# A change to a kernel

A Trainium2 kernel in Tile for eight cores. Each change is traced through the code before it is run; then its result is given, and at the end why.

## The inputs

From the reference program:

~~~python
D_MODEL = 1024
BATCH = 1
SEQ = 256
DEPTH = 2
CHUNK = 64
EPS = 1e-6
HG_HEADS = 4
HG_DK = 128
HG_DV = 128
HG_WIDTH = HG_HEADS * HG_DV
SW_HEADS = 8
KV_HEADS = 2
GROUP = SW_HEADS // KV_HEADS
HEAD_DIM = 64
SW_WIDTH = SW_HEADS * HEAD_DIM
KV_WIDTH = KV_HEADS * HEAD_DIM
WINDOW = 128
W_CHUNKS = WINDOW // CHUNK
IN_WIDTH = 4 * HG_WIDTH + SW_WIDTH + 2 * KV_WIDTH + 2 * D_MODEL
D_FF = 3584
N_EXPERTS = 8
TOP_K = 2
N_DENSE = (DEPTH + 1) // 2
N_MOE = DEPTH // 2
PLE_DIM = 256
kernel_name = "hybrid_hgrn2_swa_moe_trunk"
_drawn_inputs = setup_float32
def setup_float32(seed: int = 0) -> dict:
    key = jax.random.key(0)
    ks = jax.random.split(key, 24)
    f32 = jnp.float32
    def nrm(k, shape, fan_in):
        return jax.random.normal(k, shape, f32) * fan_in ** -0.5
    def gain(k, shape):
        return 1.0 + 0.02 * jax.random.normal(k, shape, f32)
    return {
        "x": jax.random.normal(ks[0], (BATCH, SEQ, D_MODEL), f32),
        "p": jax.random.normal(ks[1], (DEPTH, BATCH, SEQ, PLE_DIM), f32),
        "lb_logits": jax.random.normal(ks[2], (DEPTH, HG_WIDTH), f32),
        "g_mix": gain(ks[3], (DEPTH, D_MODEL)),
        "w_in": nrm(ks[4], (DEPTH, D_MODEL, IN_WIDTH), D_MODEL),
        "q_norm": gain(ks[5], (DEPTH, HEAD_DIM)),
        "k_norm": gain(ks[6], (DEPTH, HEAD_DIM)),
        "sinks": 0.5 * jax.random.normal(ks[7], (DEPTH, SW_HEADS), f32),
        "hgrn_norm": gain(ks[8], (DEPTH, HG_WIDTH)),
        "w_pa": nrm(ks[9], (DEPTH, HG_WIDTH, D_MODEL), HG_WIDTH),
        "w_pb": nrm(ks[10], (DEPTH, SW_WIDTH, D_MODEL), SW_WIDTH),
        "w_o": nrm(ks[11], (DEPTH, D_MODEL, D_MODEL), D_MODEL),
        "g_ffn": gain(ks[12], (DEPTH, D_MODEL)),
        "w_dense_gate": nrm(ks[13], (N_DENSE, D_MODEL, D_FF), D_MODEL),
        "w_dense_up": nrm(ks[14], (N_DENSE, D_MODEL, D_FF), D_MODEL),
        "w_dense_down": nrm(ks[15], (N_DENSE, D_FF, D_MODEL), D_FF),
        "w_router": nrm(ks[16], (N_MOE, D_MODEL, N_EXPERTS), D_MODEL),
        "w_moe_gate": nrm(ks[17], (N_MOE, N_EXPERTS, D_MODEL, D_FF), D_MODEL),
        "w_moe_up": nrm(ks[18], (N_MOE, N_EXPERTS, D_MODEL, D_FF), D_MODEL),
        "w_moe_down": nrm(ks[19], (N_MOE, N_EXPERTS, D_FF, D_MODEL), D_FF),
        "g_ple": gain(ks[20], (DEPTH, D_MODEL)),
        "w_ple_gate": nrm(ks[21], (DEPTH, D_MODEL, D_MODEL), D_MODEL),
        "w_ple_up": nrm(ks[22], (DEPTH, PLE_DIM, D_MODEL), PLE_DIM),
    }
def setup_float32(seed=0):
    import zlib
    import numpy as np
    out = dict(_drawn_inputs(seed))
    spreads = {}
    factors = {'q_norm': 6.389, 'k_norm': 3.697, 'sinks': 8.0, 'g_ple': 8.0}
    for name, (base, spread) in spreads.items():
        noise = np.random.default_rng([zlib.crc32(name.encode()), seed]).standard_normal(out[name].shape)
        drawn = base * np.exp(spread * noise) if base else spread * noise
        out[name] = __import__('jax').numpy.asarray(drawn.astype(out[name].dtype))
    for name, factor in factors.items():
        out[name] = (out[name] * factor).astype(out[name].dtype)
    return out
def setup_inputs():
    return {k: jnp.asarray(v).astype(jnp.bfloat16) for k, v in setup_float32(0).items()}
~~~

## The kernel

This version passes the check below. Parts that the changes do not touch are left out, as marked.

~~~python
from concourse import mybir
import concourse.bass as bass
A = mybir.AluOpType
AF = mybir.ActivationFunctionType
AX = mybir.AxisListType
BF = mybir.dt.bfloat16
F16 = mybir.dt.float16
F32 = mybir.dt.float32
G8 = [list(range(8))]
ALL = ("core_a", "core_b", "hbm")
HEAD = ("core_a", "core_b")
EPS = 1e-6
CAP = 88
MORE = (256 - CAP + 1) // 2
RING = 27
DEPTH_Q = 6
NSEM = 20
def input_shard_spec():
    return {
        "lb_logits": (None, HEAD),
        "sinks": (None, ALL),
        "hgrn_norm": (None, HEAD),
# ... lines 23 to 37 left out
def kernel(tc, ins, outs):
    nc = tc.nc
    V, S, P, T, Y = nc.vector, nc.scalar, nc.gpsimd, nc.tensor, nc.sync
# ... lines 41 to 45 left out
    with ExitStack() as es:
# ... lines 47 to 51 left out
        tmp = es.enter_context(tc.sbuf_pool(name="tmp", bufs=1))
        psp = es.enter_context(tc.psum_pool(name="psp", bufs=8))
        def ps(dt=F32):
            return psp.tile([128, 512 if dt == F32 else 1024], dt, tag="ps", name="ps")
# ... lines 56 to 58 left out
        SYNC = mybir.DependencyInfo(mybir.DependencyClass.Sync, mybir.DependencyReason.DATA)
        def ins_of(i):
            return getattr(i, "ins", i)
        def load(out, in_):
            inst = ins_of(Y.dma_start(out=out, in_=in_))
            if hold[0] is not None:
                tc.add_manual_dep(inst, hold[0].name, SYNC, reason="gate")
            elif len(paced) >= DEPTH_Q:
                tc.add_manual_dep(inst, paced[-DEPTH_Q].name, SYNC, reason="pace")
            paced.append(inst)
            return inst
        def later(t, fn):
            pending.append((t, fn))
        small = []
        def stream(gate, us, extra=0):
            hold[0] = ins_of(gate)
            for _ in range(extra):
                small.pop(0)()
            while pending and us > 0:
                t, fn = pending.pop(0)
                fn()
                us -= t
        NOSYNC = mybir.DependencyInfo(mybir.DependencyClass.NoSync, mybir.DependencyReason.DATA)
        bank_last = {}
        def after(i, prev):
            tc.add_manual_dep(ins_of(i), ins_of(prev).name, NOSYNC, reason="order")
            return i
        def in_bank_order(out, i):
            prev = bank_last.get(out.tensor.name)
            if prev is not None:
                after(i, prev)
            bank_last[out.tensor.name] = i
            return i
        def mm(out, lhsT, rhs, start, stop):
            return in_bank_order(out, T.matmul(out, lhsT, rhs, start=start, stop=stop))
        def tr(out, in_, ident):
            return in_bank_order(out, T.transpose(out, in_, ident))
        def chunk():
            return ring.tile([128, 2048], BF, tag="ring", name="ring")
        pbuf = cst.tile([128, 2048], F16, name="pbuf")
        xt = act.tile([128, 28 * CAP], BF, tag="ma", name="xt")[:, 0:2048].rearrange("p (t f) -> p t f", t=2)
        Y.dma_start(out=xt[:, 0, :], in_=ins["x"][0, 0:128, :])
        Y.dma_start(out=xt[:, 1, :], in_=ins["x"][0, 128:256, :])
        misc = cst.tile([128, 512], F16, name="misc")
        grow = cst.tile([16, 128], BF, name="grow")
        S.dma_start(out=grow[:], in_=ins["g_mix"][:, :].rearrange("l (k f) -> (l k) f", f=128))
        grow2 = cst.tile([8, 128], BF, name="grow2")
        crev, tri, ones16, id16 = (misc[:, i * 128:(i + 1) * 128] for i in range(4))
# ... lines 107 to 110 left out
        idf = cst.tile([128, 128], F32, name="idf")
        idb = cst.tile([128, 128], BF, name="idb")
        idbi = V.tensor_copy(idb[:], id16)
        onesb = cst.tile([128, 1], BF, name="onesb")
        V.memset(onesb[:], 1.0)
        mhalf = cst.tile([128, 4], F32, name="mhalf")
        V.memset(mhalf[:], -0.5)
        halves = cst.tile([128, 2], F32, name="halves")
        V.memset(halves[:, 0:1], 0.0)
        V.memset(halves[:, 1:2], 1.0)
        epsc = cst.tile([128, 1], F32, name="epsc")
        V.memset(epsc[:], EPS)
        wz = cst.tile([128, 512], F16, name="wz")
        V.memset(wz[:], 0.0)
        dummy = cst.tile([128, 1], F32, name="dummy")
        S.activation(dummy[:], epsc[:], AF.Softplus)
        flag = cst.tile([128, 1], F32, name="flag")
        V.tensor_copy(flag[:], halves[:, bass.ds(half, 1)])
        row = cst.tile([1, 2, 256], BF, name="row")
        snr = cst.tile([1, 2], BF, name="snr")
        onerow = cst.tile([1, 128], BF, name="onerow")
        V.memset(onerow[:], 1.0)
        onerf = cst.tile([1, 128], F32, name="onerf")
        V.memset(onerf[:], 1.0)
        W = [dict(), dict()]
        def load_win(l, between=None, between2=None):
            w = ins["w_in"][l].rearrange("(k p) f -> p k f", p=128)
            d = W[l]
            def sec(nm, width):
                c = chunk()
                d["_" + nm] = c[:, 0:8 * width].rearrange("p (k f) -> p k f", k=8)
                d[nm] = c[:].rearrange("p (k s f) -> p k s f", k=8, s=2) if width == 256 else d["_" + nm]
            def put(nm, a, b, reg, off):
                load(d["_" + nm][:, :, a:b], w[:, :, bass.ds(reg + off, b - a)])
            r = [lambda: (sec("fi", 256), put("fi", 0, 128, head * 128, 512)),
# ... lines 146 to 158 left out
        def load_small(l):
            d = W[l]
            pap = ins["w_pa"][l].rearrange("(k p) f -> p k f", p=128)
            pbp = ins["w_pb"][l].rearrange("(k p) f -> p k f", p=64)
            wop = ins["w_o"][l].rearrange("(p k) f -> p k f", p=128)
            def new(nm, n):
                d[nm] = wsm.tile([128, n, 128], BF, tag=nm, name=f"{nm}{l}")
            return [lambda: (new("pa", 4), load(d["pa"][:], pap)),
                    lambda: (new("pb", 8), load(d["pb"][0:64], pbp)),
                    lambda: (new("wo", 8), load(d["wo"][:], wop))]
        def load_ple(l):
            d = W[l]
            def new(nm, shape):
                d[nm] = wsm.tile([128] + shape, BF, tag=nm, name=f"{nm}{l}")
            return [lambda: (new("p", [2, 256]), load(d["p"][:], ins["p"][l, 0].rearrange("(t p) f -> p t f", p=128))),
                    lambda: (new("pu", [2, 128]), load(d["pu"][:], ins["w_ple_up"][l].rearrange("(p k) f -> p k f", p=128))),
                    lambda: (new("pg", [8, 128]), load(d["pg"][:], ins["w_ple_gate"][l].rearrange("(p k) f -> p k f", p=128)))]
        cmat = cst.tile([128, 1024], F16, name="cmat")
        mask = cst.tile([128, 1024], F16, name="mask")
        wr_b = cst.tile([128, 8], BF, name="wr_b")
        halft = cst.tile([128, 128], F16, name="halft")
        V.memset(halft[:], 0.5)
        V.memset(mask[:], 0.0)
        def half_of(t, lv, side):
            n, h = 1 << lv, 64 >> lv
            return t.rearrange("p (n s j) -> p s j n", n=n, s=2)[:, side]
        def select(out, in_, lv, sn, sj, base, cm):
            n, h = 1 << lv, 64 >> lv
            pat = [p for p in ([sj, h], [sn, n]) if p[1] > 1] if (h > 1 or n > 1) else [[0, 1]]
            if h == 1:
                out, in_ = out[:, 0, :], in_[:, 0, :]
            if n == 1:
                out, in_ = out[:, :, 0], in_[:, :, 0]
            return P.affine_select(out=out, in_=in_, pattern=pat, compare_op=A.is_ge, fill=0.0, base=base, channel_multiplier=cm)
        def decay_consts(lv):
            h = 64 >> lv
            cl = cmat[:, lv * 128:(lv + 1) * 128]
            select(half_of(cl, lv, 1), half_of(tri, lv, 1), lv, -2 * h, 0, -h, 1)
            select(half_of(cl, lv, 0), half_of(crev, lv, 0), lv, 2 * h, 0, h - 1, -1)
        def mask_consts(lv, prev):
            h = 64 >> lv
            u = half_of(mask[:, lv * 128:(lv + 1) * 128], lv, 1)
            after(select(u, half_of(halft[:], lv, 1), lv, -2 * h, 0, 0, 1), prev)
            select(u, u, lv, 2 * h, 0, h - 1, -1)
# ... lines 203 to 205 left out
        def tiny_loads(prev):
            def pq(out, in_):
                return after(P.dma_start(out=out, in_=in_), prev)
            for nm, s in (("q_norm", 0), ("k_norm", 1)):
                pq(row[0:1, 0, :].rearrange("o (l s d) -> o l s d", l=2, s=2)[:, :, s, :], ins[nm][:, :].unsqueeze(0))
            pq(snr[:], ins["sinks"][:, :].rearrange("l o -> o l"))
            for i, nm in enumerate(("g_ffn", "g_ple", "hgrn_norm", "lb_logits")):
                i = pq(grow2[2 * i:2 * i + 2, :], ins[nm][:, :])
            for lv in range(4):
                mask_consts(lv, i)
        def tiny_loads2(prev):
            for lv in range(4, 7):
                mask_consts(lv, prev)
            i = after(P.tensor_scalar(mask[:, 896:1024], id16, 0.5, None, A.mult), prev)
            after(P.dma_start(out=wr_b[:], in_=ins["w_router"][0]), i)
            after(P.dma_start(out=row[0:1, 1, :].rearrange("o (l f) -> o l f", l=2), in_=ins["lb_logits"][:, :].unsqueeze(0)), i)
# ... lines 222 to 226 left out
        fu = [chunk(), chunk()]
        def load_ff(nm, tl, i):
            src = ins[nm][0].rearrange("(k p) f -> p k f", p=128)
            load(tl[i][:, 0:1792].rearrange("p (k f) -> p k f", k=4), src[:, 4 * i:4 * i + 4, :])
        def load_fd(i):
            load(fd[i][0:112, :].rearrange("p (k f) -> p k f", k=2),
                 ins["w_dense_down"][0].rearrange("(k p) f -> p k f", p=112)[:, 2 * i:2 * i + 2, :])
# ... lines 234 to 250 left out
        def moe_chunk(lst, src, kk):
            c = chunk()
            load(c[:].rearrange("p (k f) -> p k f", k=kk), src)
            lst.append(c)
# ... lines 255 to 261 left out
        def last_down():
            c = chunk()
            for i in range(2):
                load(c[:, i * 1024:(i + 1) * 1024], dsrc[:, 26 + i, :])
            md.append(c)
# ... lines 267 to 269 left out
        xb = [cst.tile([128, 2048], F16, name=f"xb{i}") for i in range(3)]
        sgs = [cst.tile([128, 8, 2], F32, name=f"sgs{i}") for i in range(4)]
        sgm = cst.tile([128, 8, 18], F32, name="sgm")
# ... lines 273 to 275 left out
        def next_buf():
            turn[0] += 1
            return xb[(turn[0] - 1) % 3][:].rearrange("p (r f) -> p r f", r=8)
        SPREAD = "R (p k) f -> S (R p) k f"
        def send(out, in_, pat="R p f -> S p R f", a2a=False):
            r = free_sems.pop(0)
            inc = cc.remote_dma_broadcast_einops(out, in_, remote_sem=r, **({"rearrange": pat} if a2a else {"repeat": pat}), **({"sizes": {"k": 8}} if pat == SPREAD else {}))
            cc.wait_inc(r, inc, acquire=[out])
        def keep_warm(dep, n, prev=None):
            wps = ps()
            for _ in range(n):
                i = mm(wps[:], dep, wz[:], start=True, stop=True)
                if prev is not None:
                    after(i, prev)
        keep_warm(wz[:, 0:128], 6)
        gcol = cst.tile([128, 24], F32, name="gcol")
        lnlb = cst.tile([128, 128], F32, name="lnlb")
        qkg = cst.tile([128, 2, 2, 64], F32, name="qkg")
        snk = cst.tile([128, 2], F32, name="snk")
        wr = cst.tile([128, 8], F32, name="wr")
        ssq = act.tile([128, 2], F32, name="ssq0")
        sqk = tmp.tile([128, 1024], F16, tag="Dq", name="sqk", bufs=1)
        for tt in range(2):
            sqi = S.activation(sqk[:], xt[:, tt, :], AF.Square, accum_out=ssq[:, tt:tt + 1])
        pow_last = [None]
        def rstd_of(ssq_ap, n, width, nm):
            r2 = act.tile([128, 4], F32, tag="rt" + nm, name="rt" + nm)
            pow_last[0] = P.tensor_tensor(r2[:, 0:width], ssq_ap, mhalf[:, 0:width], A.pow)
            return ssq_ap, r2
        def token_diag(rt, prev=None):
            dg = tmp.tile([128, 2, 128], F16, tag="dg", name="dg")
            for tt in range(2):
                i = V.tensor_scalar(dg[:, tt, :], id16, rt[:, tt:tt + 1], 32.0, A.mult, A.mult)
                if prev is not None:
                    after(i, prev)
            return dg
        def token_bcast(dg):
            bp = ps()
            mm(bp[:, 0:256], ones16, dg[:].rearrange("p t f -> p (t f)"), start=True, stop=True)
            return bp
        def to_rb(bp, prev=None):
            rb = tmp.tile([128, 256], F32, tag="rb", name="rb")
            i = V.tensor_copy(rb[:], bp[:, 0:256])
            if prev is not None:
                after(i, prev)
            return rb
        gcol2 = cst.tile([128, 8], F32, name="gcol2")
        gfh = cst.tile([128, 2], F32, name="gfh")
        gmix1 = cst.tile([128, 1], F32, name="gmix1")
        kab = cst.tile([128, 2, 2], F32, name="kab")
        ghalf = cst.tile([128, 2], F32, name="ghalf")
        def qk_consts(prev):
            bp2 = ps()
            mm(bp2[:, 0:256], onerow[:], row[0:1, 0, :], start=True, stop=True)
            mm(bp2[:, 256:258], onerow[:], snr[:], start=True, stop=True)
            bv = bp2[:, 0:256].rearrange("p (l s d) -> p l s d", l=2, s=2)
            after(V.tensor_scalar(qkg[:, :, 0, :], bv[:, :, 0, :], 0.125, None, A.mult), prev)
            after(V.tensor_copy(qkg[:, :, 1, :], bv[:, :, 1, :]), prev)
            after(V.tensor_copy(snk[:], bp2[:, 256:258]), prev)
            after(V.tensor_copy(idf[:], id16), prev)
        def gain_consts(prev, pe_prev):
            gps2 = ps(BF)
            after(tr(gps2[:, 0:8], grow2[:, :], idb[0:8, 0:8]), pe_prev)
            after(V.tensor_copy(gcol2[:], gps2[:, 0:8]), prev)
            V.tensor_scalar(ghalf[:], gcol2[:, 4:6], -0.5 * 128 ** 0.5, None, A.mult)
            V.tensor_scalar(gfh[:], gcol2[:, 0:2], 0.5, None, A.mult)
            after(V.tensor_copy(gmix1[:], gcol[:, bass.ds(pid + 8, 1)]), prev)
        xsl = tmp.tile([128, 2, 128], BF, tag="xsl", name="xsl")
        hT = gat.tile([128, 8, 256], F16, tag="hT", name="hT")
# ... lines 345 to 347 left out
        for tt in range(2):
            for k in range(8):
                i = tr(xps[k // 2][:, k % 2 * 256 + tt * 128:k % 2 * 256 + tt * 128 + 128], xt[:, tt, k * 128:(k + 1) * 128], idb[:])
                if prev is not None:
                    after(i, prev)
                prev = i
# ... lines 354 to 356 left out
        for k in range(8):
            src = xps[k // 2][:, k % 2 * 256:k % 2 * 256 + 256]
            if k // 2 == 3:
                S.activation(hT[:, k, :], src, AF.Copy, scale=gcol[:, k:k + 1])
            else:
                V.tensor_scalar(hT[:, k, :], src, gcol[:, k:k + 1], None, A.mult)
        def own_half(hT):
            hown = gat.tile([128, 8, 128], F16, tag="hown", name="hown")
            V.tensor_copy(hown[:, 0:4, :], hT[:, 0:4, bass.ds(half * 128, 128)])
            i = V.tensor_copy(hown[:, 4:8, :], hT[:, 4:8, bass.ds(half * 128, 128)])
            return hown, i
        hown0, hoi = own_half(hT)
        after(V.tensor_scalar(ssq[:], ssq[:], 1024 * EPS, None, A.add), gci)
        V.memset(kab[:, 0, 0:1], -0.5)
        V.memset(kab[:, 0, 1:2], 0.5)
        ms, rt = rstd_of(ssq[:], 1024, 2, "x")
        tiny_loads(pow_last[0])
        scl = (ms, rt, token_diag(rt, hoi))
        after(V.tensor_copy(xsl[:], xt[:, :, bass.ds(pid * 128, 128)]), gci)
        pt = ps(BF)
        for tt in range(2):
            lt = after(tr(pt[:, tt * 128:(tt + 1) * 128], xsl[:, tt, :], idb[:]), prev)
        keep_warm(wz[:, 0:128], 3, lt)
        xs = act.tile([128, 256], F32, tag="xr", name="xs0", bufs=3)
        after(V.tensor_copy(xs[:], pt[:, 0:256]), hoi)
        def ple_up(l):
# ... lines 383 to 386 left out
            pT = tmp.tile([128, 512], BF, tag="pT", name="pT")
            V.tensor_copy(pT[:], pt[:, 0:512])
            pp = ps()
            for kk in range(2):
                if l == 0:
                    mm(pp[:, 0:256], W[l]["pu"][:, kk, :], pT[:, kk * 256:(kk + 1) * 256], start=kk == 0, stop=kk == 1)
            if l == 1:
                for tt in range(2):
                    for kk in range(2):
                        mm(pp[:, tt * 128:(tt + 1) * 128], pT[:, kk * 256 + tt * 128:kk * 256 + tt * 128 + 128], W[l]["pu"][:, kk, :], start=kk == 0, stop=kk == 1)
            pu = act.tile([128, 256], F32, tag="pu", name=f"pu{l}")
            V.tensor_scalar(pu[:], pp[:, 0:256], 0.5, None, A.mult)
            return pu
        st_done = [None]
        def stats_payload(x_sl, width, nm, hxf=None, xs_=1.0):
            sq = tmp.tile([128, 256], BF, tag="sq", name="sq")
            sqi = S.activation(sq[:], x_sl, AF.Square, scale=xs_)
            if nm == "mix1":
                after(S.activation(lnlb[:], lnlb[:], AF.Softplus), sqi)
            sp = ps()
            for tt in range(2):
                mm(sp[:, tt * width:tt * width + 1], sq[:, tt * 128:(tt + 1) * 128], onesb[:, 0:1], start=True, stop=True)
                if width > 1:
                    mm(sp[:, tt * width + 1:tt * width + 9], hxf[:, tt * 128:(tt + 1) * 128], wr[:], start=True, stop=True)
            st = act.tile([128, 2 * width], F32, name="st" + nm)
            if width == 1:
                st_done[0] = V.tensor_scalar(st[:], sp[:, 0:2], 128 * EPS, None, A.add)
            else:
                stv, spv = (a.rearrange("p (t c) -> p t c", t=2) for a in (st[:], sp[:, 0:2 * width]))
                V.tensor_scalar(stv[:, :, 0:1], spv[:, :, 0:1], 128 * EPS, None, A.add)
                st_done[0] = V.tensor_copy(stv[:, :, 1:], spv[:, :, 1:])
            return st
        def norm_gather(x_sl, gc, nm, nload, nwarm=8, data_first=False, xs_=1.0, diag=True, pat="R p f -> S p R f"):
            pay = act.tile([128, 256], F16, tag="pay", name="pay" + nm, bufs=4)
            done = V.tensor_scalar(pay[:], x_sl, gc, None, A.mult)
            hg = next_buf()
            sg = sgs.pop(0)
            if data_first:
                send(hg, pay[:], pat)
            st = stats_payload(x_sl, 1, nm, xs_=xs_)
            send(sg[:], st[:])
            if not data_first:
                send(hg, pay[:], pat)
            stream(st_done[0], nload)
            keep_warm(pay[:, 0:128], nwarm)
            s2 = act.tile([128, 2], F32, name="s2" + nm)
            V.tensor_reduce(s2[:], sg[:].rearrange("p r c -> p c r"), AX.X, A.add)
            ms, rt = rstd_of(s2[:], 1024, 2, "x")
            return hg, (ms, rt, token_diag(rt) if diag else None)
        def mixer(l, hT, scl, nl, hl, hown=None):
            w = W[l]
            ms, rt, dg = scl
            nrt = tmp.tile([128, 5], F32, tag="nrt", name="nrt")
            rown = nrt[:, 2:3]
            V.tensor_copy(rown, rt[:, bass.ds(half, 1)])
            V.tensor_scalar(nrt[:, 0:1], rown, -32.0, None, A.mult)
            V.tensor_scalar(nrt[:, 1:2], rt[:, 0:1], -32.0, None, A.mult)
            V.tensor_scalar(nrt[:, 3:5], rt[:, 0:2], 32.0, None, A.mult)
            if hown is None:
                hown, _ = own_half(hT)
            fiw = w["fi"].rearrange("p k s f -> p k (s f)")
            fps = ps()
            for t in (0, 1) if l == 0 else (1, 0):
                for k in range(8):
                    mm(fps[:, t * 256:t * 256 + 256], hown[:, k, :] if t == 0 else hT[:, k, 0:128], fiw[:, k, :], start=k == 0, stop=k == 7)
            fv = fps[:].rearrange("p (t s f) -> p t s f", t=2, s=2)
            lf = tmp.tile([128, 2, 128], F16, tag="lf", name="lf")
            iv = tmp.tile([128, 2, 128], F16, tag="iv", name="iv")
            if l == 0:
                for t in range(2):
                    sl = S.activation(lf[:, t, :], fv[:, t, 0, :], AF.Softplus, scale=nrt[:, t:t + 1])
            else:
                zb = tmp.tile([128, 2, 128], F32, tag="zb", name="zb")
                l1 = tmp.tile([128, 2, 128], F32, tag="l1", name="l1")
                for t in (1, 0):
                    V.scalar_tensor_tensor(zb[:, t, :], fv[:, t, 0, :], nrt[:, t:t + 1], lnlb[:], A.mult, A.subtract)
                    S.activation(l1[:, t, :], fv[:, t, 0, :], AF.Softplus, scale=nrt[:, t:t + 1])
                for t in (1, 0):
                    sl = S.activation(zb[:, t, :], zb[:, t, :], AF.Softplus)
                    V.tensor_tensor(lf[:, t, :], l1[:, t, :], zb[:, t, :], A.subtract)
            sps = ps()
            for tt in range(2):
                for k in range(8):
                    mm(sps[:, tt * 192:tt * 192 + 192], hT[:, k, tt * 128:(tt + 1) * 128], w["sw"][:, k, :], start=k == 0, stop=k == 7)
            qk = sps[:, 0:384].rearrange("p (t c) -> p t c", t=2)[:, :, 0:128]
            sq2 = tmp.tile([128, 2, 128], F32, tag="sq2", name="sq2")
            sqi = after(S.activation(sq2[:], qk, AF.Square), sl)
            bp = token_bcast(dg)
            qps = ps()
# ... lines 476 to 478 left out
            D = tmp.tile([128, 8, 128], F16, tag="D", name="D", bufs=1)
            eps_ = []
            for b in range(2):
                ep = ps()
                epl = after(mm(ep[:], lf[:, 0, :], cmat[:, b * 512:(b + 1) * 512], start=True, stop=True), qpl)
                eps_.append(ep)
            gp = ps()
            gate_mm = lambda sl: [mm(gp[:, s * 256:(s + 1) * 256], w["gt"][:, k, s, :], hT[:, k, :], start=k == 0, stop=k == 7) for s in sl for k in range(8)]
            rbo = tmp.tile([128, 128], F32, tag="rbo", name="rbo")
            rboi = V.tensor_copy(rbo[:], bp[:, bass.ds(half * 128, 128)])
            zq = tmp.tile([128, 3, 128], F32, tag="zq", name="zq")
            zqi = V.tensor_tensor(zq[:], qps[:, 0:384].rearrange("p (a f) -> p a f", a=3), rbo[:].unsqueeze(1).broadcast_to([128, 3, 128]), A.mult)
            th = tmp.tile([128, 3, 128], F32, tag="sg", name="sg", bufs=1)
            tht = after(S.activation(th[:], zq[:], AF.Tanh, scale=0.5), sqi)
            for b in range(2):
                tht = after(S.activation(D[:, b * 4:b * 4 + 4, :].rearrange("p a f -> p (a f)"), eps_[b][:], AF.Exp, scale=-1.0), tht)
            for t in range(2):
                tht = after(S.activation(iv[:, t, :], fv[:, t, 1, :], AF.Copy, scale=nrt[:, t:t + 1]), tht)
            if l == 0:
                qk_consts(zqi)
            rp = ps()
            after(mm(rp[:, 0:128], crev, lf[:, 1, :], start=True, stop=True), epl)
            kd = tmp.tile([128, 128], F32, tag="kd", name="kd")
            tht = after(S.activation(kd[:], rp[:, 0:128], AF.Exp, scale=-1.0), tht)
            kp = tmp.tile([128, 128], F32, tag="kp", name="kp")
            after(S.activation(kp[:], lf[:, 1, :], AF.Exp, scale=-1.0), tht)
            P.tensor_scalar(kp[:], kp[:], -0.5, 0.5, A.mult, A.add)
            kd2 = tmp.tile([128, 128], F16, tag="kd2", name="kd2")
            V.scalar_tensor_tensor(kd2[:], kd[:], flag[:, 0:1], kp[:], A.mult, A.mult)
            spl = mm(rp[:, 128:256], kd2[:], iv[:, 1, :], start=True, stop=True)
            st = tmp.tile([128, 128], F16, tag="st", name="st")
            V.tensor_copy(st[:], rp[:, 128:256])
            ss = tmp.tile([128, 2, 2], F32, tag="ss", name="ss")
            V.tensor_reduce(ss[:].rearrange("p s t -> p t s"), sq2[:].rearrange("p t (s d) -> p t s d", s=2), AX.X, A.add)
            ev = tmp.tile([128, 2, 2], F32, tag="ev", name="ev")
            V.tensor_scalar(ev[:], ms[:, 0:2].unsqueeze(1).broadcast_to([128, 2, 2]), EPS / 1024, None, A.mult)
            V.scalar_tensor_tensor(ev[:], ss[:], 1.0 / 64, ev[:], A.mult, A.add)
            rq = tmp.tile([128, 2, 2], F32, tag="rq", name="rq")
# ... lines 517 to 520 left out
            qn = tmp.tile([128, 2, 2, 64], F32, tag="qn", name="qn")
# ... lines 522 to 531 left out
            kk = tmp.tile([128, 128], F16, tag="kk", name="kk")
            V.tensor_scalar(kk[:], th[:, 0, :], kab[:, l, 0:1], kab[:, l, 1:2], A.mult, A.add)
            q = tmp.tile([128, 128], F16, tag="q", name="q")
            V.scalar_tensor_tensor(q[:], th[:, 1, :], 1.0, zq[:, 1, :], A.add, A.mult)
            qkT = tmp.tile([64, 512], F32, tag="qkT", name="qkT", bufs=1)
# ... lines 537 to 541 left out
            Dq = tmp.tile([128, 8, 128], F16, tag="Dq", name="Dq", bufs=1)
            Dk = tmp.tile([128, 7, 128], F16, tag="Dk", name="Dk", bufs=1)
            Sm = tmp.tile([128, 1024], F16, tag="Sm", name="Sm", bufs=1)
# ... lines 545 to 547 left out
            def levels(b):
                nk = 4 - b
                V.tensor_tensor(Dk[:, 4 * b:4 * b + nk, :], D[:, 4 * b:4 * b + nk, :], kk[:].unsqueeze(1).broadcast_to([128, nk, 128]), A.mult)
                dq_last[0] = V.tensor_tensor(Dq[:, 4 * b:4 * b + 4, :], D[:, 4 * b:4 * b + 4, :], q[:].unsqueeze(1).broadcast_to([128, 4, 128]), A.mult)
                sp = ps()
                for i in range(4):
                    lv = b * 4 + i
                    if lv < 7:
                        mm(sp[:, i * 128:(i + 1) * 128], Dk[:, lv, :], Dq[:, lv, :], start=True, stop=True)
                    else:
                        mm(sp[:, i * 128:(i + 1) * 128], kk[:], q[:], start=True, stop=True)
                return sp
            def masked(b, sp, prev):
                smi = V.tensor_tensor(Sm[:, b * 512:(b + 1) * 512], sp[:], mask[:, b * 512:(b + 1) * 512], A.mult)
                if prev is not None:
                    after(smi, prev)
                smi_last[0] = smi
                for i in range(4):
                    mm(op[:, 0:128], Sm[:, (4 * b + i) * 128:(4 * b + i + 1) * 128], iv[:, 0, :], start=b + i == 0, stop=False)
# ... lines 567 to 579 left out
            mx = tmp.tile([128, 10], F32, tag="mx", name="mx")
# ... lines 581 to 583 left out
            pr = tmp.tile([128, 2, 128], F16, tag="pr", name="pr")
# ... lines 585 to 600 left out
            v3 = tmp.tile([128, 3, 64], F16, tag="v3", name="v3")
# ... lines 602 to 605 left out
            pT = tmp.tile([128, 256], F16, tag="prT", name="prT")
            S.activation(pT[:], pps[:, 0:256], AF.Copy)
            pay = act.tile([128, 256], F16, tag="pay", name=f"ypay{l}", bufs=4)
            sq = tmp.tile([128, 128], F32, tag="osq", name="osq")
            so = tmp.tile([128, 2], F32, tag="so", name="so")
            S.activation(sq[:], op[:, 0:128], AF.Square, accum_out=so[:, 0:1])
            o16 = tmp.tile([128, 128], F16, tag="o16", name="o16")
            o16i = V.tensor_copy(o16[:], op[:, 0:128])
            ro = tmp.tile([128, 1], F32, tag="ro", name="ro")
            V.tensor_scalar(so[:, 1:2], so[:, 0:1], 128 * EPS, None, A.add)
            P.tensor_tensor(ro[:], so[:, 1:2], mhalf[:, 0:1], A.pow)
            gs = tmp.tile([128, 128], F32, tag="gs", name="gs")
# ... lines 618 to 624 left out
            dgo = tmp.tile([128, 128], F16, tag="dgo", name="dgo")
# ... lines 626 to 632 left out
            for i in gate_mm([1]):
                gl = after(i, dgm)
            keep_warm(wz[:, 0:128], 3 - l, gl)
            rb = to_rb(bp, done)
            gt = tmp.tile([128, 2, 256], F32, tag="gt", name="gt", bufs=1)
            V.tensor_tensor(gt[:], gp[:].rearrange("p (s f) -> p s f", s=2), rb[:].unsqueeze(1).broadcast_to([128, 2, 256]), A.mult)
            gtf = gt[:].rearrange("p s f -> p (s f)")
            S.activation(gtf, gtf, AF.Tanh, scale=0.5)
            pap = ps()
            for h in range(4):
                mm(pap[:, 0:256], w["pa"][:, h, :], yg[:, 2 * h:2 * h + 2, 0:128], start=h == 0, stop=h == 3)
            pbp = [ps(), ps()]
            for h in range(8):
                for par in range(2):
                    b = par * 64
                    pbl = mm(pbp[par][:, 0:128], w["pb"][b:b + 64, h, :], yg[b:b + 64, h, 128:256], start=h == 0, stop=h == 7)
            keep_warm(wz[:, 0:128], 3, pbl)
            m1 = tmp.tile([128, 256], F32, tag="m1", name="m1")
            V.scalar_tensor_tensor(m1[:], gt[:, 0, :], 1.0, pap[:, 0:256], A.add, A.mult)
            m2 = tmp.tile([128, 256], F32, tag="m2", name="m2")
# ... lines 653 to 655 left out
            mp = act.tile([128, 256], F16, tag="pay", name=f"mpay{l}", bufs=4)
            done = V.tensor_tensor(mp[:], m1[:], m2[:], A.add)
            m_g = next_buf()
            send(m_g, mp[:], SPREAD)
            stream(done, nl[1], l)
            if l == 0:
                after(V.tensor_copy(wr[:], wr_b[:]), done)
                rowd = cst.tile([1, 128], F32, name="rowd")
                after(V.tensor_tensor(rowd[:], row[0:1, 1, 0:128], row[0:1, 1, 128:256], A.subtract), done)
                lps = ps()
                mm(lps[:, 0:128], onerf[:], rowd[:], start=True, stop=True)
                V.tensor_copy(lnlb[:], lps[:, 0:128])
            keep_warm(mp[:, 0:128], 4)
            wp = ps()
            add_split(wp[:, 0:256], hl)
            for k in range(8):
                wol = mm(wp[:, 0:256], w["wo"][:, k, :], m_g[:, k, :], start=False, stop=k == 7)
            keep_warm(wz[:, 0:128], 2, wol)
            return wp[:, 0:256]
        def split16(x_sl, f, nm):
            hl = tmp.tile([128, 2, 256], F16, tag="hl", name="hl" + nm)
            V.tensor_scalar(hl[:, 0, :], x_sl, f, None, A.mult)
            V.scalar_tensor_tensor(hl[:, 1, :], x_sl, f, hl[:, 0, :], A.mult, A.subtract)
            return hl
        def add_split(out, hl):
            for i in range(2):
                mm(out, id16, hl[:, i, :], start=i == 0, stop=False)
        def reduce_scatter(part, done, hl, nload, l):
            rx = next_buf()
            send(rx, part, "R p S f -> S p R f", a2a=True)
            stream(done, nload)
            pu = ple_up(l)
            keep_warm(part[:, 0, 0:128], 4)
            rp = ps()
            add_split(rp[:, 0:256], hl)
            for r in range(8):
                mm(rp[:, 0:256], id16, rx[:, r, :], start=False, stop=r == 7)
            return rp[:, 0:256], pu
        def keep(x_ps, f, nm):
            x = act.tile([128, 256], F32, tag="xr", name="x" + nm, bufs=3)
            V.tensor_scalar(x[:], x_ps, f, None, A.mult)
            return x
        def ple(l, x_ps, pu, nload):
            hT, (_, _, dg) = norm_gather(x_ps, gcol2[:, 2 + l:3 + l], f"ple{l}", nload, nwarm=7, pat=SPREAD)
            x_sl = keep(x_ps, 1.0, f"2_{l}")
            rb = to_rb(token_bcast(dg))
            pp = ps()
            for k in range(8):
                mm(pp[:, 0:256], W[l]["pg"][:, k, :], hT[:, k, :], start=k == 0, stop=k == 7)
            th = tmp.tile([128, 256], F32, tag="th", name="th")
            V.tensor_tensor(th[:], pp[:, 0:256], rb[:], A.mult)
            S.activation(th[:], th[:], AF.Tanh, scale=0.5)
            V.scalar_tensor_tensor(th[:], th[:], 1.0, pu[:], A.add, A.mult)
            xn = act.tile([128, 256], F32, tag="xr", name=f"xn{l}", bufs=3)
            V.tensor_tensor(xn[:], x_sl[:], th[:], A.add)
            return xn
        def ple_out(l, x_ps, pu):
            hT, (_, rt, _) = norm_gather(x_ps, gcol2[:, 2 + l:3 + l], f"ple{l}", 99, nwarm=7, diag=False, pat=SPREAD)
            x_sl = keep(x_ps, 1.0, f"2_{l}")
            xp = ps()
            for tt in range(2):
                tr(xp[:, tt * 128:(tt + 1) * 128], x_sl[:, tt * 128:(tt + 1) * 128], idf[:])
            xT = tmp.tile([128, 2, 128], F32, tag="xT", name="xT")
            V.tensor_copy(xT[:].rearrange("p t f -> p (t f)"), xp[:, 0:256])
            rh = tmp.tile([128, 2], F32, tag="rh", name="rh")
            V.tensor_scalar(rh[:], rt[:, 0:2], 16.0, None, A.mult)
            opay = act.tile([128, 2, 128], BF, name="opay")
            th = tmp.tile([128, 2, 128], F32, tag="th", name="th")
            for tt in range(2):
                pp = ps()
                for k in range(8):
                    mm(pp[:, 0:128], hT[:, k, tt * 128:(tt + 1) * 128], W[l]["pg"][:, k, :], start=k == 0, stop=k == 7)
                S.activation(th[:, tt, :], pp[:, 0:128], AF.Tanh, scale=rh[:, tt:tt + 1])
                V.scalar_tensor_tensor(th[:, tt, :], th[:, tt, :], 1.0, pu[:, tt * 128:(tt + 1) * 128], A.add, A.mult)
                V.tensor_tensor(opay[:, tt, :], xT[:, tt, :], th[:, tt, :], A.add)
            return opay
        wp = mixer(0, hT, scl, (2.9, 3.0), split16(xs[:], 2.0, "a0"), hown0)
        hT, (_, _, dg) = norm_gather(wp, gfh[:, 0:1], "ffn0", 15.2, nwarm=5, data_first=True, xs_=0.5)
        x1 = keep(wp, 0.5, "1_0")
        hl = split16(x1[:], 1.0, "b0")
        av = tmp.tile([128, 4, 256], F16, tag="Sm", name="av", bufs=1)
        for m in range(4):
            pgu = ps()
            for s, tl in enumerate((fg, fu)):
                for k in range(8):
                    wv = tl[k // 4][:, 0:1792].rearrange("p (k f) -> p k f", k=4)
                    mm(pgu[0:112, s * 256:(s + 1) * 256], wv[:, k % 4, m * 112:m * 112 + 112], hT[:, k, :], start=k == 0, stop=k == 7)
            if m == 0:
                rb = to_rb(token_bcast(dg))
            th = tmp.tile([128, 256], F32, tag="fth", name="fth")
            gu = tmp.tile([128, 2, 256], F32, tag=("D", "Dq")[m % 2], name="gu", bufs=1)
            V.tensor_tensor(gu[0:112], pgu[0:112, :].rearrange("p (s f) -> p s f", s=2), rb[0:112, :].unsqueeze(1).broadcast_to([112, 2, 256]), A.mult)
            S.activation(th[0:112, :], gu[0:112, 0, :], AF.Tanh, scale=0.5)
            z = tmp.tile([128, 256], F32, tag="fz", name="fz")
            P.tensor_tensor(z[0:112, :], gu[0:112, 0, :], gu[0:112, 1, :], A.mult)
            V.tensor_scalar(th[0:112, :], th[0:112, :], 0.5, 0.5, A.mult, A.add)
            V.tensor_tensor(av[0:112, m, :], th[0:112, :], z[0:112, :], A.mult)
        part = pbuf[:].rearrange("p (d f) -> p d f", d=8)
        for d in range(0, 8, 2):
# ... lines 755 to 759 left out
            if d % 4:
                done = V.tensor_copy(part[:, d:d + 2, :].rearrange("p a f -> p (a f)"), dp[:])
            else:
                S.activation(part[:, d:d + 2, :].rearrange("p a f -> p (a f)"), dp[:], AF.Copy)
        lbt = cst.tile([128, 1], F32, name="lbt")
        tc.add_manual_dep(ins_of(V.tensor_tensor(lbt[:], gcol2[:, 6:7], gcol2[:, 7:8], A.subtract)), ins_of(done).name,
                          mybir.DependencyInfo(mybir.DependencyClass.NoSync, mybir.DependencyReason.DATA), reason="order")
        S.activation(lbt[:], lbt[:], AF.Tanh, scale=0.5)
        V.tensor_scalar(kab[:, 1, 0:1], lbt[:], -0.25, -0.25, A.mult, A.add)
        V.tensor_scalar(kab[:, 1, 1:2], lbt[:], 0.25, 0.25, A.mult, A.add)
        x2p, pu = reduce_scatter(part, done, hl, 3, 0)
        xn = ple(0, x2p, pu, 3.9)
        hT, scl = norm_gather(xn[:], gmix1[:, 0:1], "mix1", 14.8, nwarm=5)
        wp = mixer(1, hT, scl, (3, 3), split16(xn[:], 2.0, "a1"))
        hxf = tmp.tile([128, 256], F32, tag="hxf", name="hxf")
        V.tensor_scalar(hxf[:], wp, gfh[:, 1:2], None, A.mult)
        st = stats_payload(wp, 9, "moe", hxf, xs_=0.5)
        hx16 = tmp.tile([128, 256], F16, tag="hx16", name="hx16")
        V.tensor_copy(hx16[:], hxf[:])
        pt = ps(F16)
        for tt in range(2):
            tr(pt[:, tt * 128:(tt + 1) * 128], hx16[:, tt * 128:(tt + 1) * 128], id16)
        hpay = act.tile([128, 256], F16, tag="pay", name="hpay", bufs=4)
        done = V.tensor_copy(hpay[:], pt[:, 0:256])
        htm = next_buf()
        sg = sgm
        send(sg[:], st[:])
        send(htm, hpay[:])
        stream(done, 999)
        x1 = keep(wp, 0.5, "1_1")
        hl = split16(x1[:], 1.0, "b1")
        keep_warm(hpay[:, 0:128], 5)
        L = act.tile([128, 2, 9], F32, name="L")
        V.tensor_reduce(L[:].rearrange("p t c -> p (t c)"), sg[:].rearrange("p r c -> p c r"), AX.X, A.add)
        _, rt = rstd_of(L[:, :, 0], 1024, 2, "x")
        m8 = act.tile([128, 2, 8], F32, name="m8")
        for tt in range(2):
            V.max(m8[:, tt, :], L[:, tt, 1:9])
        own = act.tile([128, 2], F32, name="own")
        V.tensor_copy(own[:], L[:, :, bass.ds(pid + 1, 1)].rearrange("p t o -> p (t o)"))
        iota = act.tile([128, CAP], F32, name="iota")
        P.iota(iota[:], pattern=[[1, CAP]], base=1, channel_multiplier=0, allow_small_or_imprecise_dtypes=True)
        sel16 = act.tile([128, 2], F16, name="sel16")
        V.tensor_tensor(sel16[:], own[:], m8[:, :, 1], A.is_ge)
        cp = ps()
        mm(cp[:, 0:2], tri, sel16[:], start=True, stop=False)
        mm(cp[:, 1:2], ones16, sel16[:, 0:1], start=False, stop=True)
        pos = act.tile([128, 2], F32, name="pos")
        V.tensor_tensor(pos[:], sel16[:], cp[:, 0:2], A.mult)
        gate = act.tile([128, 2], F32, name="gate")
        cnt = act.tile([128, 2], mybir.dt.int32, name="cnt")
        def gates(prev):
            dd = act.tile([128, 2], F32, name="dd")
            after(V.tensor_tensor(dd[:], m8[:, :, 1], m8[:, :, 0], A.subtract), prev)
            V.tensor_tensor(dd[:], dd[:], rt[:, 0:2], A.mult)
            w2 = act.tile([128, 2], F32, name="w2")
            S.activation(w2[:], dd[:], AF.Tanh, scale=16.0)
            is1 = act.tile([128, 2], F32, name="is1")
# ... lines 818 to 821 left out
            sel8 = act.tile([128, 2, 8], F16, name="sel8")
# ... lines 823 to 828 left out
            fullest = act.tile([128, 1], F32, name="fullest")
            V.tensor_reduce(fullest[:], ncp[:, 0:8], AX.X, A.max)
            V.tensor_copy(cnt[:, 1:2], fullest[:])
        def gather(n):
            Pd = act.tile([128, 2, CAP], F16, tag="Pd", name="Pd")
            for tt in range(2):
                pd = V.tensor_scalar(Pd[:, tt, 0:n], iota[:, 0:n], pos[:, tt:tt + 1], rt[:, tt:tt + 1], A.is_equal, A.mult)
            hs = act.tile([128, 8, CAP], F16, tag="hs", name="hs")
# ... lines 837 to 847 left out
        def scatter_weights(n, clear=False):
            Pg = act.tile([128, 2, CAP], F16, tag="Pg", name="Pg")
            for tt in range(2):
                V.tensor_scalar(Pg[:, tt, 0:n], iota[:, 0:n], pos[:, tt:tt + 1], gate[:, tt:tt + 1], A.is_equal, A.mult)
            pgp = ps(F16)
            for tt in range(2):
                tr(pgp[0:n, tt * 128:(tt + 1) * 128], Pg[:, tt, 0:n], id16)
            PgT = act.tile([128, 256], F16, tag="PgT", name="PgT")
            if clear:
                after(P.memset(PgT[:], 0.0), pd)
            V.tensor_copy(PgT[0:n, :], pgp[0:n, 0:256])
            return PgT
        def swiglu(n, gc, uc, hs, out):
            pg_ = ps()
            pu_ = ps()
            for pt_, c in ((pg_, gc), (pu_, uc)):
                wv = c[:].rearrange("p (k f) -> p k f", k=8)
                for i in range(2):
                    for k in range(8):
                        mm(pt_[:, i * n:(i + 1) * n], wv[:, k, i * 128:(i + 1) * 128], hs[:, k, 0:n], start=k == 0, stop=k == 7)
            th = tmp.tile([128, 2 * CAP], F32, tag="mth", name="mth")
            S.activation(th[:, 0:2 * n], pg_[:, 0:2 * n], AF.Tanh, scale=0.5)
            z = tmp.tile([128, 2 * CAP], F32, tag="mz", name="mz")
            V.scalar_tensor_tensor(z[:, 0:2 * n], th[:, 0:2 * n], 1.0, pg_[:, 0:2 * n], A.add, A.mult)
            two = lambda a: a[:, 0:2 * n].rearrange("p (a c) -> p a c", a=2)
            V.scalar_tensor_tensor(out, two(z), 0.5, two(pu_), A.mult, A.mult)
        def down(n, yp, c, m, first, last):
            wv = c[:].rearrange("p (k f) -> p k f", k=2)
            for i in range(2):
                for hh in range(2):
                    mm(yp[hh][0:n, :], m[:, i, 0:n], wv[:, i, hh * 512:(hh + 1) * 512], start=first and i == 0, stop=last and i == 1)
        def scatter(n, ys, PgT):
            for d in range(0, 8, 2):
                dp = ps()
                for q_ in range(2):
                    mm(dp[:, q_ * 256:(q_ + 1) * 256], ys[0:n, (d + q_) * 128:(d + q_ + 1) * 128], PgT[0:n, :], start=True, stop=True)
                pv = more[:, d:d + 2, :].rearrange("p a f -> p (a f)")
                V.tensor_tensor(pv, pv, dp[:], A.add)
        pgall = xb[1][:].rearrange("p (r f) -> p r f", r=8)
        more = gat.tile([128, 8, 256], F16, tag="hT", name="more")
        hs, pd = gather(CAP)
        after(P.memset(more[:], 0.0), pd)
        ma = act.tile([128, 28, CAP], F16, tag="ma", name="ma")
        for j in range(14):
# ... lines 892 to 894 left out
            if j == 2:
                PgT = scatter_weights(CAP, True)
                send(pgall, PgT[:])
        pu = ple_up(1)
# ... lines 899 to 903 left out
        yT = tmp.tile([128, 8, CAP], F16, tag="D", name="yT", bufs=1)
        ys = tmp.tile([128, 1024], F16, tag="Dq", name="ys", bufs=1)
# ... lines 906 to 911 left out
                V.tensor_copy(dst, src)
        for b in range(4):
            tp = ps(F16)
            for d in range(2):
                tr(tp[0:CAP, d * 128:(d + 1) * 128], yT[:, 2 * b + d, :], id16)
            if b % 2:
                S.activation(ys[0:CAP, b * 256:b * 256 + 256], tp[0:CAP, 0:256], AF.Copy)
            else:
                V.tensor_copy(ys[0:CAP, b * 256:b * 256 + 256], tp[0:CAP, 0:256])
        rx = xb[0][:, 0:1024].rearrange("p (r f) -> p r f", r=8)
        send(rx, ys[:].rearrange("p (s f) -> p s f", s=8), "R p S f -> S p R f", a2a=True)
        keep_warm(yT[:].rearrange("p a c -> p (a c)")[:, 0:128], 3)
        n_own = nc.values_load(cnt[0:1, 0:1], min_val=0, max_val=256)
        n_max = nc.values_load(cnt[0:1, 1:2], min_val=0, max_val=256)
        with tc.If(n_own > CAP):
            acc = chunk()[:].bitcast(F32)
            V.tensor_scalar(pos[:], pos[:], -float(CAP), None, A.add)
            with tc.For_i(0, 2, 1):
                hs, _ = gather(MORE)
                PgT = scatter_weights(MORE)
                V.memset(acc, 0.0)
                with tc.For_i(0, 14, 1) as j:
                    cs = [chunk() for _ in range(3)]
                    for c, src, kk in ((cs[0], gsrc[:, :, bass.ds(j * 256, 256)], 8), (cs[1], usrc[:, :, bass.ds(j * 256, 256)], 8), (cs[2], dsrc[:, bass.ds(j * 2, 2), :], 2)):
                        Y.dma_start(out=c[:].rearrange("p (k f) -> p k f", k=kk), in_=src)
                    m2 = act.tile([128, 2, CAP], F16, tag="ma", name="m2")
                    swiglu(MORE, cs[0], cs[1], hs, m2[:, :, 0:MORE])
                    yp = [ps(), ps()]
                    down(MORE, yp, cs[2], m2, True, True)
                    for hh in range(2):
                        av2 = acc[0:MORE, hh * 512:(hh + 1) * 512]
                        V.tensor_tensor(av2, av2, yp[hh][0:MORE, :], A.add)
                ys2 = tmp.tile([128, 1024], F16, tag="D", name="ys2", bufs=1)
                V.tensor_copy(ys2[0:MORE, :], acc[0:MORE, :])
                scatter(MORE, ys2, PgT)
                V.tensor_scalar(pos[:], pos[:], -float(MORE), None, A.add)
        rxm = pbuf[:].rearrange("p (r f) -> p r f", r=8)
        send(rxm, more[:], "R p S f -> S p R f", a2a=True)
        with tc.If(n_max > CAP):
            mp = ps()
            for r in range(8):
                mm(mp[:, 0:256], id16, rxm[:, r, :], start=r == 0, stop=r == 7)
            V.tensor_tensor(x1[:], x1[:], mp[:, 0:256], A.add)
            V.tensor_copy(hl[:, 0, :], x1[:])
            V.tensor_tensor(hl[:, 1, :], x1[:], hl[:, 0, :], A.subtract)
        keep_warm(wz[:, 0:128], 3)
        rp = ps()
        add_split(rp[:, 0:256], hl)
        for r in range(8):
            mm(rp[:, 0:256], rx[0:CAP, r, :], pgall[0:CAP, r, :], start=False, stop=r == 7)
        x2p = rp[:, 0:256]
        turn[0] += 2
        opay = ple_out(1, x2p, pu)
        og = xb[0][:].bitcast(BF).rearrange("p (t r f) -> p t r f", t=2, r=8)
        for tt, eng in enumerate((Y, S)):
            send(og[:, tt], opay[:, tt, :])
            eng.dma_start(out=outs[0][0, tt * 128:(tt + 1) * 128, :], in_=og[:, tt].rearrange("p r f -> p (r f)"))
~~~

## The check

Each version is built for the chip and then run in the instruction-level simulator with its race detector on. The run must end, and the outputs must be finite and agree with the reference within bounds. A version can fail by a data race, a semaphore race, a deadlock, NaN or inf, wrong values, a read of memory that it has not written, or a refusal by the build. The simulator fills memory that was never written with NaN and refuses most reads of bytes that still belong to an earlier tile. Tile gives a tile its slot at its first write; tiles of one tag take their slots in the order in which the code first writes them, while other ready work may be reordered; a deadlock over slots is found when the kernel is built.

## Change 1, to the kernel above

~~~diff
--- before.py
+++ after.py
@@ -398,9 +398,10 @@
             V.tensor_scalar(pu[:], pp[:, 0:256], 0.5, None, A.mult)
             return pu
         st_done = [None]
-        def stats_payload(x_sl, width, nm, hxf=None, xs_=1.0):
+        sq_done = [None]
+        def stats_payload(x_sl, width, nm, hxf=None, xs_=1.0, unit=1.0):
             sq = tmp.tile([128, 256], BF, tag="sq", name="sq")
-            sqi = S.activation(sq[:], x_sl, AF.Square, scale=xs_)
+            sqi = sq_done[0] = S.activation(sq[:], x_sl, AF.Square, scale=xs_)
             if nm == "mix1":
                 after(S.activation(lnlb[:], lnlb[:], AF.Softplus), sqi)
             sp = ps()
@@ -410,20 +411,22 @@
                     mm(sp[:, tt * width + 1:tt * width + 9], hxf[:, tt * 128:(tt + 1) * 128], wr[:], start=True, stop=True)
             st = act.tile([128, 2 * width], F32, name="st" + nm)
             if width == 1:
-                st_done[0] = V.tensor_scalar(st[:], sp[:, 0:2], 128 * EPS, None, A.add)
+                st_done[0] = V.tensor_scalar(st[:], sp[:, 0:2], unit, 128 * EPS * unit, A.mult, A.add)
             else:
                 stv, spv = (a.rearrange("p (t c) -> p t c", t=2) for a in (st[:], sp[:, 0:2 * width]))
                 V.tensor_scalar(stv[:, :, 0:1], spv[:, :, 0:1], 128 * EPS, None, A.add)
                 st_done[0] = V.tensor_copy(stv[:, :, 1:], spv[:, :, 1:])
             return st
-        def norm_gather(x_sl, gc, nm, nload, nwarm=8, data_first=False, xs_=1.0, diag=True, pat="R p f -> S p R f"):
+        def norm_gather(x_sl, gc, nm, nload, nwarm=8, data_first=False, xs_=1.0, diag=True, pat="R p f -> S p R f", unit=1.0):
             pay = act.tile([128, 256], F16, tag="pay", name="pay" + nm, bufs=4)
-            done = V.tensor_scalar(pay[:], x_sl, gc, None, A.mult)
             hg = next_buf()
             sg = sgs.pop(0)
             if data_first:
+                V.tensor_scalar(pay[:], x_sl, gc, None, A.mult)
                 send(hg, pay[:], pat)
-            st = stats_payload(x_sl, 1, nm, xs_=xs_)
+            st = stats_payload(x_sl, 1, nm, xs_=xs_, unit=unit)
+            if not data_first:
+                after(V.tensor_scalar(pay[:], x_sl, gc, None, A.mult), sq_done[0])
             send(sg[:], st[:])
             if not data_first:
                 send(hg, pay[:], pat)
@@ -710,22 +713,20 @@
             V.tensor_tensor(xn[:], x_sl[:], th[:], A.add)
             return xn
         def ple_out(l, x_ps, pu):
-            hT, (_, rt, _) = norm_gather(x_ps, gcol2[:, 2 + l:3 + l], f"ple{l}", 99, nwarm=7, diag=False, pat=SPREAD)
+            hT, (_, rt, _) = norm_gather(x_ps, gcol2[:, 2 + l:3 + l], f"ple{l}", 99, nwarm=7, diag=False, pat=SPREAD, unit=1.0 / 256)
             x_sl = keep(x_ps, 1.0, f"2_{l}")
             xp = ps()
             for tt in range(2):
                 tr(xp[:, tt * 128:(tt + 1) * 128], x_sl[:, tt * 128:(tt + 1) * 128], idf[:])
             xT = tmp.tile([128, 2, 128], F32, tag="xT", name="xT")
             V.tensor_copy(xT[:].rearrange("p t f -> p (t f)"), xp[:, 0:256])
-            rh = tmp.tile([128, 2], F32, tag="rh", name="rh")
-            V.tensor_scalar(rh[:], rt[:, 0:2], 16.0, None, A.mult)
             opay = act.tile([128, 2, 128], BF, name="opay")
             th = tmp.tile([128, 2, 128], F32, tag="th", name="th")
             for tt in range(2):
                 pp = ps()
                 for k in range(8):
                     mm(pp[:, 0:128], hT[:, k, tt * 128:(tt + 1) * 128], W[l]["pg"][:, k, :], start=k == 0, stop=k == 7)
-                S.activation(th[:, tt, :], pp[:, 0:128], AF.Tanh, scale=rh[:, tt:tt + 1])
+                S.activation(th[:, tt, :], pp[:, 0:128], AF.Tanh, scale=rt[:, tt:tt + 1])
                 V.scalar_tensor_tensor(th[:, tt, :], th[:, tt, :], 1.0, pu[:, tt * 128:(tt + 1) * 128], A.add, A.mult)
                 V.tensor_tensor(opay[:, tt, :], xT[:, tt, :], th[:, tt, :], A.add)
             return opay
@@ -945,18 +946,13 @@
                 V.tensor_copy(ys2[0:MORE, :], acc[0:MORE, :])
                 scatter(MORE, ys2, PgT)
                 V.tensor_scalar(pos[:], pos[:], -float(MORE), None, A.add)
+        rp = ps()
+        add_split(rp[:, 0:256], hl)
         rxm = pbuf[:].rearrange("p (r f) -> p r f", r=8)
         send(rxm, more[:], "R p S f -> S p R f", a2a=True)
         with tc.If(n_max > CAP):
-            mp = ps()
             for r in range(8):
-                mm(mp[:, 0:256], id16, rxm[:, r, :], start=r == 0, stop=r == 7)
-            V.tensor_tensor(x1[:], x1[:], mp[:, 0:256], A.add)
-            V.tensor_copy(hl[:, 0, :], x1[:])
-            V.tensor_tensor(hl[:, 1, :], x1[:], hl[:, 0, :], A.subtract)
-        keep_warm(wz[:, 0:128], 3)
-        rp = ps()
-        add_split(rp[:, 0:256], hl)
+                mm(rp[:, 0:256], id16, rxm[:, r, :], start=False, stop=False)
         for r in range(8):
             mm(rp[:, 0:256], rx[0:CAP, r, :], pgall[0:CAP, r, :], start=False, stop=r == 7)
         x2p = rp[:, 0:256]
~~~

### Trace

1. The diff, in order.
 - `stats_payload`: new list `sq_done`, new argument `unit`. The width-1 result becomes `sp*unit + 128*EPS*unit`, written to `st` from PSUM `sp`.
 - `norm_gather`: when `data_first` is false, the write of `pay` moves after `stats_payload` and gets an ordering edge to the Square. The name `done` goes.
 - `ple_out`: passes `unit=1.0/256`. Tile `rh` goes, and `rt` becomes the Tanh scale.
 - Tail: `rp` and its `add_split` move ahead of `send(rxm, ...)`. The `mp` tile, three vector instructions and one `keep_warm` go. Eight matmuls in `tc.If(n_max > CAP)` now target `rp` with `start=False, stop=False`.

2. Is the new `V.tensor_scalar(st[:], sp[:, 0:2], unit, 128 * EPS * unit, A.mult, A.add)` legal and right? It has one PSUM input, two immediates and an fp32 SBUF output, the form already used in `V.tensor_scalar(kp...)`'s sibling `V.tensor_scalar(kab[:, 1, 0:1], lbt[:], -0.25, -0.25, A.mult, A.add)`. For `ffn0`, `ple0` and `mix1`, `unit` is 1.0. Multiplying by 1.0 changes no bit and the addend is the old `128 * EPS`. The width-9 branch ignores `unit`, and the `moe` call passes none.

3. Does 1/256 replace the factor 16 exactly? Per core st = (q + 128·EPS)/256. The reduce over eight ranks gives (Q + 1024·EPS)/256. `rstd_of` raises this to -0.5, giving 16·(Q + 1024·EPS)^-0.5. The old code formed `rt*16` in `rh`, so the scale is the same. With `diag=False`, `token_diag` does not run, and the returned `ms` is discarded as `_`. No other reader sees the rescaled statistics.

4. Can `rt[:, tt:tt+1]` serve as the activation scale? It is an fp32 `[128,1]` SBUF slice of a `[128, 4]` tile. The pow writes `r2[:, 0:width]` with width 2, so columns 0 and 1 are both written. The writer is `P` and the reader `S`; Tile emits the cross-engine wait from the tile access. Both tile reads start at partition 0. No later `rstd_of` claims tag `rtx`, so a longer lifetime blocks nobody.

5. Who writes `pay` before its readers? With `data_first=True` (`ffn0`), `V.tensor_scalar(pay...)` stands directly before `send(hg, pay[:], pat)`. Otherwise it stands before `send(sg...)`, hence before `send(hg, ...)` and `keep_warm(pay[:, 0:128], nwarm)`. Both branches write once. `done` in `norm_gather` has no remaining reader: the gate is `stream(st_done[0], nload)`.

6. Does `sq_done[0]` name the right instruction? `stats_payload` assigns it in the same call, before the edge is made, so nothing stale or None is used. The edge is NoSync from a vector instruction to a scalar one. A cross-engine NoSync edge already exists in `after(P.memset(more[:], 0.0), pd)`.

7. Does NoSync leave a PSUM collision? In `ple0` and `ple1`, `x_sl` is PSUM, read by ScalarE (Square) and by VectorE (pay). The Trainium skill's PSUM page says even two reads of one bank and quadrant collide. The NoSync edge alone would not separate them. Tile's bank tracker, however, serializes same-bank accesses by two engines within one tensor. It follows trace order, now Square then pay, and the edge points the same way. `keep(x_ps, ...)` is VectorE after both.

8. Could the new order close a cycle? The chain is Square → matmul into `sp` → st → send, and Square → pay → send. `st` needs nothing from `pay`. If VectorE takes `st` first, `st` waits only for PE, which waits for Square. For `mix1`, the Softplus on `lnlb` also follows Square and needs no `pay`. The `pay` tag has the same sequence of first writes. Semaphore pops from `free_sems` keep the order st, then data. No cycle.

9. Tail values. Old: x1 + Σ rxm, split into fp16 hi and lo, then added. New: `rp` starts with `add_split`, i=0 `start=True`, i=1 `start=False`. If the block runs, r=0..7 add `id16`ᵀ·rxm[r]; then r=0..7 add the rx products, the last with `stop=True`. The sum is the same, with one rounding into `hl` fewer. If skipped, the old path is unchanged.

10. Accumulation bits. Is there another `first_mm` in `rp`'s bank while the group is open? `rp` is one live tile of `psp`, padded to a bank, and two live tiles do not share one. Inside the block, all eight matmuls now lack `start`; `add_split` i=0 cleared the bits and wrote all 128 partitions by columns 0:256, so the rest accumulate on those columns. No stale bit matters.

11. What orders the matmuls across the block? All are on TensorE, whose matmuls complete in program order per the Trainium skill's TensorE page. `in_bank_order` chains `add_split` i=1 → r=0 inside → r=7 inside → first rx matmul outside. The tensor accesses also give WAW edges along it. Edges out of a block existed before through `hl`, written inside and read by `add_split` outside. A manual NoSync edge whose endpoint lies inside an If is possibly new, depending on how `out.tensor.name` is made; the Trainium skill does not say how the builder treats it. No printed line makes it fail.

12. Removed waits. The removed vector instructions waited on PE for `mp` and on earlier readers of `x1` and `hl`. Their only later consumer was `add_split`, now satisfied by `hl = split16(x1[:], 1.0, "b1")`, long before. `x1` has no later reader. `rxm` is read by PE as before, after `cc.wait_inc(r, inc, acquire=[out])`.

13. Slots. Before `rp` stand the `ps` tiles of the first If; after it come `ple_out`'s statistics, warm-up, `xp` and `pp` tiles. `rp` lives until `keep` and the Square read it. Fewer than eight are live, and two `ps()` calls were removed. `rp`'s first write needs `id16`, `hl`, a free slot and, by the order of first writes, the `ps` tiles before it, none dependent on later work, so there is likely no slot deadlock.

14. Weighing. No fault appears in the statistics, in the moved `pay`, or in the accumulation. The riskiest new access is the `rp` group held open across `tc.If(n_max > CAP)`; it is closed by `add_split(rp[:, 0:256], hl)` starting the bank unconditionally and by the final `stop=r == 7` after the block. The remaining doubt is builder treatment of the edge into the block. The forecast is a pass.

Verdict before the run: it passes the check (chance of passing: 82 in 100).

### Result

The version passed the check.

## Why change 1 passed

A near version deadlocked:

~~~text
concourse.bass_interp.DeadlockException: Deadlock detected!
Tile ps_2315 (needed by I-2296, BassTileConditionalBlock from kernel.py::929) is waiting for a slot of tag 'ps' (without tag= or offset=, a tile's tag is its name) of pool 'psp' (bufs=8); only 1 of that tag's slots is held (by ps_2265), but this control-flow block can't start until as many are free as its body uses.
If the tiles on a line above must be live at the same time, raise bufs= for their tag or give some of them another tag.
Core 0, ins I-2433, InstRemoteDMABroadcastHostgenTriggerAnt from kernel.py::282 deadlocked waiting for instruction I-2423, InstTensorTensor from kernel.py::886 to complete in instruction I-2433
[cut]
~~~

From that version to this one:

~~~diff
--- before.py
+++ after.py
@@ -923,6 +923,4 @@
         send(rx, ys[:].rearrange("p (s f) -> p s f", s=8), "R p S f -> S p R f", a2a=True)
         keep_warm(yT[:].rearrange("p a c -> p (a c)")[:, 0:128], 3)
-        rp = ps()
-        add_split(rp[:, 0:256], hl)
         n_own = nc.values_load(cnt[0:1, 0:1], min_val=0, max_val=256)
         n_max = nc.values_load(cnt[0:1, 1:2], min_val=0, max_val=256)
@@ -949,4 +947,6 @@
                 scatter(MORE, ys2, PgT)
                 V.tensor_scalar(pos[:], pos[:], -float(MORE), None, A.add)
+        rp = ps()
+        add_split(rp[:, 0:256], hl)
         rxm = pbuf[:].rearrange("p (r f) -> p r f", r=8)
         send(rxm, more[:], "R p S f -> S p R f", a2a=True)
~~~

The easiest place to break was the position of `rp = ps()`. Its bank is written by `add_split`, and its last readers come after both conditional blocks, so it is held across whatever block follows its first write.

In the near version those two lines stood before `with tc.If(n_own > CAP)`. Counting down its hunk, that `If` is the block named as kernel.py::929. Its printed body calls `ps()` nine times: `pgp`, `pg_`, `pu_`, two in `yp` and four `dp`. `gather` is partly left out.

The message gives the rule: the block "can't start until as many are free as its body uses". Of `bufs=8` one was held, by ps_2265 (likely `rp`). Seven free were not enough, so the body needs all eight. `rp` could be released only after the block, so each waited on the other. I-2433, a remote DMA send, waited on I-2423, likely the add in `scatter`.

Here `rp` follows that block. Tiles of one tag are first written in code order, so `add_split` cannot take a bank early although its operands are ready. The second block, `tc.If(n_max > CAP)`, no longer has `mp = ps()` and claims no new bank. The group then stays valid: `start` only in `add_split`, `stop` only at the last `rx` matmul.

On a chip. No chip run of this version is shown, and a pass in the simulator leaves that open.

The trace in hindsight. The forecast was right. Steps 9 to 12 carry the arithmetic and accumulation. Step 13 decided the slots and noted that the first `If` stands before `rp`, but its "Fewer than eight are live" is not the test the builder applies. A block asks for its whole body's slots before starting, and in the near version one live tile was enough to deadlock. Step 14 named the block after `rp` as the risk and missed the one before it.

Step 2 is false in "`V.tensor_scalar(kp...)`": the code has `P.tensor_scalar(kp[:], ...)`, and the `kab` line quoted reads SBUF `lbt`, not PSUM.

The result settles step 11's doubt about a NoSync edge into an `If`: the build accepts it. Step 13's count of live tiles took in the first `If`, whose `gather` is partly left out.

To carry over. When a PSUM tile is moved so that it is held across a Tile conditional block, count the slots of its tag that the whole block body uses against those left free, not only the tiles live at once. Check on which side of the block its first write stands.
